# A change to a kernel

A Trainium2 kernel in raw Bass. Each change is traced through the code before it is run; then its result is given, and at the end why.

## The inputs

From the reference program:

~~~python
D_MODEL = 1024
BATCH = 1
SEQ = 512
DEPTH = 1
GRID_W = 64
NA_HEADS = 8
NA_HEAD_DIM = 64
NA_WIDTH = NA_HEADS * NA_HEAD_DIM
WIN_H_MAX = 8
WIN_W = 16
GLA_HEADS = 4
GLA_DK = 64
GLA_DV = 128
GLA_KEY_WIDTH = GLA_HEADS * GLA_DK
GLA_VAL_WIDTH = GLA_HEADS * GLA_DV
GLA_GATE_RANK = 16
GLA_GATE_NORMALIZER = 16.0
GLA_CHUNK = 64
MIX_WIDTH = NA_WIDTH + GLA_VAL_WIDTH
IN_SIZES = (NA_WIDTH, NA_WIDTH, NA_WIDTH, GLA_KEY_WIDTH, GLA_KEY_WIDTH, GLA_VAL_WIDTH, GLA_VAL_WIDTH, GLA_GATE_RANK, GLA_GATE_RANK)
IN_PROJ_WIDTH = sum(IN_SIZES)
N_GROUPS = 4
EXPERTS_PER_GROUP = 8
N_EXPERTS = N_GROUPS * EXPERTS_PER_GROUP
TOP_K_IN_GROUP = 2
D_FF_EXPERT = 512
RMS_EPS = 1e-6
kernel_name = 'hybrid_na_gla_hiermoe_encoder'
_drawn_inputs = setup_inputs
def setup_inputs(seed: int = 0) -> dict:
    key = jax.random.key(seed)
    ks = jax.random.split(key, 20)
    nrm = lambda k, shape, scale: jax.random.normal(k, shape, jnp.float32) * scale
    L = DEPTH
    return {
        'x': nrm(ks[0], (BATCH, SEQ, D_MODEL), 1.0),
        'norm_mix_g': 1.0 + nrm(ks[1], (L, D_MODEL), 0.01),
        'w_in': nrm(ks[2], (L, D_MODEL, IN_PROJ_WIDTH), D_MODEL ** -0.5),
        'w_g2_f': nrm(ks[3], (L, GLA_GATE_RANK, GLA_KEY_WIDTH), GLA_GATE_RANK ** -0.5),
        'b_g_f': nrm(ks[4], (L, GLA_KEY_WIDTH), 0.1),
        'w_g2_b': nrm(ks[5], (L, GLA_GATE_RANK, GLA_KEY_WIDTH), GLA_GATE_RANK ** -0.5),
        'b_g_b': nrm(ks[6], (L, GLA_KEY_WIDTH), 0.1),
        'gla_norm_g': 1.0 + nrm(ks[7], (L, GLA_DV), 0.01),
        'rpb': nrm(ks[8], (L, NA_HEADS, 2 * WIN_H_MAX - 1, 2 * WIN_W - 1), 0.02),
        'w_out': nrm(ks[9], (L, MIX_WIDTH, D_MODEL), MIX_WIDTH ** -0.5),
        'norm_ffn_g': 1.0 + nrm(ks[10], (L, D_MODEL), 0.01),
        'w_grp': nrm(ks[11], (L, D_MODEL, N_GROUPS), D_MODEL ** -0.5),
        'b_grp': nrm(ks[12], (L, N_GROUPS), 0.01),
        'w_exp': nrm(ks[13], (L, D_MODEL, N_EXPERTS), D_MODEL ** -0.5),
        'b_exp': nrm(ks[14], (L, N_EXPERTS), 0.01),
        'w_gate': nrm(ks[15], (L, N_EXPERTS, D_MODEL, D_FF_EXPERT), D_MODEL ** -0.5),
        'w_up': nrm(ks[16], (L, N_EXPERTS, D_MODEL, D_FF_EXPERT), D_MODEL ** -0.5),
        'w_down': nrm(ks[17], (L, N_EXPERTS, D_FF_EXPERT, D_MODEL), D_FF_EXPERT ** -0.5),
        'final_norm_g': 1.0 + nrm(ks[18], (D_MODEL,), 0.01),
    }
def setup_inputs(seed=0):
    import zlib
    import numpy as np
    out = dict(_drawn_inputs(seed))
    spreads = {}
    factors = {'norm_mix_g': 2.865,
     'b_g_f': 2.755,
     'gla_norm_g': 6.659,
     'rpb': 8.0,
     'norm_ffn_g': 3.817,
     'b_grp': 5.223,
     'b_exp': 5.499,
     'final_norm_g': 5.814}
    for name, (base, spread) in spreads.items():
        noise = np.random.default_rng([zlib.crc32(name.encode()), seed]).standard_normal(out[name].shape)
        drawn = base * np.exp(spread * noise) if base else spread * noise
        out[name] = __import__('jax').numpy.asarray(drawn.astype(out[name].dtype))
    for name, factor in factors.items():
        out[name] = (out[name] * factor).astype(out[name].dtype)
    return out
~~~

## The kernel

This version passes the check below. Parts that the changes do not touch are left out, as marked.

~~~python
from contextlib import ExitStack
import concourse.bass as bass
from concourse import mybir
ALU = mybir.AluOpType
ACT = mybir.ActivationFunctionType
AX = mybir.AxisListType
F32 = mybir.dt.float32
BF16 = mybir.dt.bfloat16
U32 = mybir.dt.uint32
I32 = mybir.dt.int32
P = 128
D = 1024
T = 512
TT = T // P
KC = D // P
# ... lines 16 to 18 left out
NA_HEADS, NA_DIM = 8, 64
# ... lines 20 to 23 left out
NKEY = KEY_W * ROWS
# ... lines 25 to 35 left out
EXPERTS = GROUPS * PER_GROUP
FF = 512
FC = FF // P
SLOTS = 64
RING = 3
UNITS = 11
SETS = 4
LAST = EXPERTS - 1
PIECES = 4
HALVED = range(25, LAST)
EPS = 1e-6
# ... lines 47 to 49 left out
UNIT_BANKS = 2
GV_UNITS = range(1, 5)
# ... lines 52 to 60 stand in the diff
def landed(e, of_halved, of_3):
    return sum(of_halved if n in HALVED else of_3 if n == 3 else 16 for n in range(e % SETS, e + 1, SETS))
def ff_chunk(k):
    return slice(256 * (k // 2) + k % 2, 256 * (k // 2) + 256, 2)
def words(kib):
    return int(kib * 256)
def mixer_and_moe(nc, x, x_T, rpb, w_in, w_g2, b_g, gla_g, g_mix, w_out, g_ffn_T, w_r, b_r, w_gate, w_up, w_down, g_fin,
                  c_small, c_mask, c_scan, c_tok, out, limit=SLOTS):
    with ExitStack() as ctx:
        arena = ctx.enter_context(nc.sbuf_tensor("arena", [P, words(219)], F32))
        pbank = [ctx.enter_context(nc.psum_tensor(f"bank{i}", [P, 512], F32)) for i in range(8)]
# ... lines 72 to 74 left out
        y_tok = nc.dram_tensor("y_tok", [2 * T * 2, D // 2], F32).ap()
        def sem(name):
            return ctx.enter_context(nc.semaphore(name))
        def at(kib, *shape):
            n = 1
            for s in shape:
                n *= s
            v = arena[:, words(kib):words(kib) + n]
            if len(shape) == 2:
                return v.rearrange("p (a b) -> p a b", b=shape[1])
            if len(shape) == 3:
                return v.rearrange("p (a b c) -> p a b c", b=shape[1], c=shape[2])
            return v
        hT = at(0, KC, T)
        w_buf = [at(16, KC, 512), at(32, KC, 512)]
        bias = at(48, NA_HEADS, 3, NKEY)
# ... lines 91 to 126 left out
        h2_part = [[at(179 + 6 * t + 2 * i, D // 2).bitcast(BF16).rearrange("p (k q) -> p k q", k=KC) for i in range(3)]
                   for t in range(TT)]
        junk2 = at(209, D // 2)
# ... lines 130 to 134 left out
        gfb = at(128, D)
# ... lines 136 to 138 left out
        def take(n):
            v = small[:, pos[0]:pos[0] + n]
            pos[0] += n
            return v
        ident, upper, causal, iota, iota1 = take(128), take(128), take(64), take(SLOTS), take(SLOTS)
        gmix, bg = take(8), take(4)
        b_r_sb = take(LG)
        gffn = take(KC)
        ssq, root, rstd = take(TT), take(TT), take(TT)
        dec = take(4 * NCH).rearrange("p (m n) -> p m n", m=4)
        oss, oroot, orstd = (take(16).rearrange("p (t h) -> p t h", t=TT) for _ in range(3))
        nmax, psum_, rsum = (take(32).rearrange("p (u h) -> p u h", h=2) for _ in range(3))
        ssq2 = take(2 * TT).rearrange("p (t h) -> p t h", h=2)
        root2, rstd2 = take(TT), take(TT)
# ... lines 153 to 158 stand in the diff
        def rtake(*shape):
            n = 1
# ... lines 161 to 179 left out
        hidT = at(205, 2, 2, SLOTS)
        hid = [at(206 + i, 256) for i in range(RING)]
        y_sb = [at(209 + 2 * i, 512) for i in range(RING)]
        pick = [at(215 + 0.5 * i, TT * SLOTS // 2).bitcast(BF16).rearrange("p (t s) -> p t s", t=TT)
                for i in range(RING)]
# ... lines 185 to 191 left out
        def gate_and_up(e, k, cols):
            gate = gate_unit(e)[:, k, cols]
            step = words(unit_kib[(3 * e + 1) % UNITS] - unit_kib[3 * e % UNITS])
            return bass.AP(gate.tensor, gate.offset, [gate.ap[0], [step, 2], gate.ap[-1]])
        def down_unit(e):
# ... lines 197 to 206 stand in the diff
        row_lo, row_hi = tok_c[:, 0:TT].unsqueeze(2), tok_c[:, TT:2 * TT].unsqueeze(2)
        row_odd, half_col = tok_c[:, 2 * TT:2 * TT + 1], tok_c[:, 2 * TT + 1:]
        later = extra[:, 80:84].unsqueeze(2)
        sooner = extra[:, 84:88].unsqueeze(2)
        page = extra[:, 88:96].rearrange("p (t k) -> p t k", k=2)
        by_slot = [at(207 + 0.5 * k, TT * SLOTS // 2).bitcast(BF16).rearrange("p (t s) -> p t s", t=TT) for k in range(2)]
        by_expert = [at(208 + 1.25 * k, TT * 5 * EXPERTS // 2).bitcast(BF16).rearrange("p (t a e) -> p t a e", t=TT, a=5)
                     for k in range(2)]
# ... lines 215 to 220 stand in the diff
        g_sil = at(132, FF)
        g_hid = at(134, FF)
        g_hidT = at(136, FC, P)
        g_cw = at(138, TT, EXPERTS)
        g_col = at(139, TT, 1)
# ... lines 226 to 231 left out
        sumsq_done, ms_done, root_done, rstd_done = sem("sumsq_done"), sem("ms_done"), sem("root_done"), sem("rstd_done")
# ... lines 233 to 247 left out
        s_done, s_added, nmax_done = sem("s_done"), sem("s_added"), sem("nmax_done")
        exp_done, rsum_done, p_scaled = sem("exp_done"), sem("rsum_done"), sem("p_scaled")
# ... lines 250 to 256 stand in the diff
        route_step, cdiff_done, cexp_done = sem("route_step"), sem("cdiff_done"), sem("cexp_done")
        first_picked, picked = sem("first_picked"), sem("picked")
# ... lines 259 to 262 left out
        last_gu_in, last_d_in = [sem(f"last_gu_in{i}") for i in range(PIECES)], [sem(f"last_d_in{i}") for i in range(2)]
        y_stored = [sem(f"y_stored{i}") for i in range(RING)]
        xt_done, xt_evicted, gu_done, sil_done = sem("xt_done"), sem("xt_evicted"), sem("gu_done"), sem("sil_done")
        hid_done, ht_done, ht_evicted, d_done, y_evicted = (sem("hid_done"), sem("ht_done"), sem("ht_evicted"),
                                                            sem("d_done"), sem("y_evicted"))
# ... lines 268 to 274 stand in the diff
            sem("a_T"), sem("a_copied"), sem("a_w"), sem("a_gu"), sem("a_sil"), sem("a_hid"), sem("a_d"), sem("a_acc"),
            sem("a_cw"))
        x_d = x.rearrange("b (t p) d -> (b t) p d", p=P)
        out_d = out.rearrange("b (t p) d -> (b t) p d", p=P)
# ... lines 279 to 286 left out
        halves = [slice(0, KC // 2), slice(KC // 2, KC)]
        all_k = slice(0, KC)
# ... lines 289 to 292 left out
        def _(sp):
# ... lines 294 to 350 left out
            def load_over_residual(t):
# ... lines 352 to 354 left out
                sp.wait_ge(sumsq_done, TT + 2 * (t + 1))
# ... lines 356 to 381 left out
            sp.wait_ge(d_done, LAST - 3)
            for part in range(PIECES):
                ks = slice(part * KC // PIECES, (part + 1) * KC // PIECES)
                sp.dma_start(gate_unit(LAST)[:, ks], wg_d[LAST][:, ks]).then_inc(last_gu_in[part], 16)
                sp.dma_start(up_unit(LAST)[:, ks], wu_d[LAST][:, ks]).then_inc(last_gu_in[part], 16)
            sp.wait_ge(gu_done, LAST - 2)
            for h in range(2):
                sp.dma_start(down_unit(LAST)[:, 2 * h:2 * h + 2].rearrange("p c d -> p (c d)"),
                             wd_d[LAST][:, h]).then_inc(last_d_in[h], 16)
            sp.wait_ge(d_done, EXPERTS - 2)
            sp.dma_start(gfb, g_fin.broadcast_to((P, D))).then_inc(gf_in, 16)
            for i in range(RING):
                sp.wait_ge(y_stored[i], 16 * len(range(i, LAST, RING)))
            for t in range(TT):
                for k in (1, 0):
                    sp.dma_start(got[k][:, t], y_tok_d[k, t]).then_inc(pages_in[t], 16)
            sp.wait_ge(most_done, 1)
            general = sp.value_load(most[0:1, 0:1], min_val=0, max_val=T)
            with sp.If(general > limit):
                sp.wait_ge(d_done, EXPERTS)
                with sp.Fori(0, EXPERTS) as e:
                    sp.wait_ge(a_acc, TT * 2 * e + 1)
# ... lines 404 to 416 stand in the diff
        @block.tensor
        def _(pe):
# ... lines 419 to 689 left out
            def pick_rows(e, t0, t1):
# ... lines 691 to 694 left out
                for t in range(t0, t1):
                    if e == 0:
                        pe.wait_ge(parts_done, 2 * (t + 1))
                    for k in range(KC):
                        for i in range(3):
                            mm = pe.matmul(pbank[3][:, k * SLOTS:(k + 1) * SLOTS], h2_part[t][i][:, k], pick[e % RING][:, t],
# ... lines 701 to 703 left out
            def last_hot_T():
                pe.wait_ge(picked, EXPERTS)
                for t in range(TT):
                    mm = pe.transpose(pbank[3][:, t * P:(t + 1) * P], last_hot[:, t], ident)
                mm.then_inc(xt_done, 1)
            def residual_rows(t, half):
                for i in range(3):
# ... lines 711 to 716 stand in the diff
                    if e not in HALVED:
                        pe.wait_ge(wu_in[e % SETS], landed(e, 32, 32))
# ... lines 719 to 733 stand in the diff
                            pe.matmul(both[:, 0], xT[:, k], gate_unit(e)[:, k, cols], start=(k == 0), stop=False)
                            mm = pe.matmul(both[:, 1], xT[:, k], up_unit(e)[:, k, cols], start=False, stop=(k == KC - 1))
# ... lines 736 to 738 left out
            def hidden_T(e):
                pe.wait_ge(hid_done, e + 1)
                pe.nop(nofuse=True)
                for cc in range(2):
                    mm = pe.transpose(pbank[4][:, cc * P:(cc + 1) * P], hid[e % RING][:, cc:256:2], ident)
                mm.then_inc(ht_done, 1)
            def down(e):
                pe.wait_ge(ht_evicted, e + 1)
                if e < LAST:
                    pe.wait_ge(wd_in[e % SETS], landed(e, 16, 32))
                for kc in range(FC):
# ... lines 750 to 756 stand in the diff
            def destinations():
                pe.wait_ge(rows_split, 1)
# ... lines 759 to 780 left out
            def later_rows(t):
                pe.wait_ge(pages_in[t], 32)
                for half in range(2):
                    pe.matmul(pbank[SHARE_BANK[2 * t + half]][:], later_diag[:, t], got[1][:, t, half * 512:(half + 1) * 512],
                              start=False, stop=False)
            def last_rows(t):
                for half in range(2):
                    rows = slice(64 * half, 64 * half + 64)
                    pe.matmul(pbank[SHARE_BANK[2 * t + half]][:], last_pick[rows, t], y_sb[LAST % RING][rows],
                              start=False, stop=True).then_inc(share_done, 1)
            for e in range(EXPERTS):
                gate_up(e)
                if e == 0:
# ... lines 794 to 821 stand in the diff
                for t in range(TT):
                    for g in range(2):
                        if 2 * t + g >= 1:
                            pe.wait_ge(a_copied, 2 * t + g)
                        for k in range(4):
                            for i in range(3):
                                mm = pe.matmul(pbank[0][:, k * P:(k + 1) * P], h2_part[t][i][:, 4 * g + k], ident_b,
# ... lines 829 to 831 left out
                with pe.Fori(0, EXPERTS) as e:
                    pe.wait_ge(a_w, 48 * e + 48)
                    for t in range(TT):
                        c = TT * e + t
                        for g in range(2):
                            for k in range(KC):
                                mm = pe.matmul(pbank[1 + g][:], g_hT[t][:, k], (up_unit(LAST) if g else gate_unit(LAST))[:, k],
# ... lines 839 to 842 left out
                        for k in range(FC):
                            mm = pe.transpose(pbank[3][:, k * P:(k + 1) * P], g_hid[:, ff_chunk(k)], ident)
# ... lines 845 to 853 left out
        def _(act):
            def scaled_copy(dst, src, scale):
                return nc.scalar.activation(dst, src, ACT.Identity, scale=scale)
            for t in range(TT):
                act.wait_ge(x_in_sb[t], 16)
                nc.scalar.activation(junk[:, t], x1[:, t], ACT.Square, accum_out=ssq[:, t:t + 1]).then_inc(sumsq_done, 1)
                act.wait_ge(ms_done, t + 1)
                nc.scalar.activation(root[:, t:t + 1], ssq[:, t:t + 1], ACT.Sqrt).then_inc(root_done, 1)
# ... lines 862 to 866 left out
            for m in range(4):
                act.wait_ge(gates_done, m + 1)
                nc.scalar.activation(gz[:, m], pbank[6 + m % 2][:], ACT.Identity, bias=bg[:, m:m + 1]).then_inc(z_done, 1)
# ... lines 870 to 872 left out
            nc.scalar.activation(gE, gd, ACT.Exp, scale=-1.0).then_inc(soft_step, 1)
            act.wait_ge(soft_step, 2)
            nc.scalar.activation(gd, gE, ACT.Ln, bias=1.0).then_inc(soft_step, 1)
            act.wait_ge(rstd_done, TT)
# ... lines 877 to 883 left out
            nc.scalar.activation(gE, gd, ACT.Exp, scale=1.0 / 16).then_inc(decay_exps, 1)
            nc.scalar.activation(gz, gd, ACT.Exp, scale=-1.0 / 16).then_inc(decay_exps, 1)
            act.wait_ge(d3_done, 2)
            act.wait_ge(q_rel_done, 1)
            nc.scalar.activation(gE, gd, ACT.Exp, scale=1.0 / 16).then_inc(decay_exps, 1)
            gbn = gb.rearrange("p m (n i) -> p m n i", i=CHUNK)
            nc.scalar.activation(dec[:, 0:2], gbn[:, 0:2, :, CHUNK - 1], ACT.Exp, scale=1.0 / 16).then_inc(decay_exps, 1)
            nc.scalar.activation(dec[:, 2:4], gbn[:, 2:4, :, 0], ACT.Exp, scale=1.0 / 16).then_inc(decay_exps, 1)
            gla_q_evict(3)
            act.wait_ge(k_rel_done, 1)
            nc.scalar.activation(gz, gb, ACT.Exp, scale=1.0 / 16).then_inc(decay_exps, 1)
            act.wait_ge(bias_done, 3 * NA_HEADS)
            for t in range(TT):
                act.wait_ge(unit_done, 10 + t)
                nc.scalar.copy(rg[:, t], pbank[(9 + t) % 2][:])
                nc.scalar.activation(r_exp[:, t], pbank[(9 + t) % 2][:], ACT.Exp, scale=-1.0).then_inc(unit_evicted, 1)
# ... lines 900 to 911 left out
            for m in range(4):
                act.wait_ge(unit_done, 14 + m)
                nc.scalar.activation(na_q[:, m].rearrange("p (w r) -> p w r", r=ROWS),
                                     pbank[(13 + m) % 2][:].rearrange("p (r w) -> p w r", w=GRID_W),
                                     ACT.Identity, scale=NA_DIM ** -0.5).then_inc(unit_evicted, 1)
# ... lines 917 to 931 left out
            nc.scalar.activation(oroot, oss, ACT.Sqrt).then_inc(oroot_done, 1)
# ... lines 933 to 965 left out
            def square(t, half):
                act.wait_ge(x1_done, 2 * t + half + 1)
                act.wait_ge(sumsq_done, TT + 2 * t + half)
                nc.scalar.activation(junk2, x1[:, t, half * 512:(half + 1) * 512], ACT.Square, scale=D ** -0.5,
                                     accum_out=ssq2[:, t, half:half + 1]).then_inc(sumsq_done, 1)
            def square_root(t):
                act.wait_ge(ms_done, TT + t + 1)
                nc.scalar.activation(root2[:, t:t + 1], ssq2[:, t, 0:1], ACT.Sqrt).then_inc(root_done, 1)
# ... lines 974 to 1020 left out
            nc.scalar.activation(oroot[:, 0, 0:1], oss[:, 0, 0:1], ACT.Silu)
            def silu(e):
# ... lines 1023 to 1038 stand in the diff
            general = act.value_load(most[0:1, 0:1], min_val=0, max_val=T)
            with act.If(general > limit):
# ... lines 1041 to 1046 left out
                with act.Fori(0, EXPERTS) as e:
                    for t in range(TT):
                        c = TT * e + t
                        act.wait_ge(a_gu, c + 1)
                        nc.scalar.activation(g_sil, pbank[1][:], ACT.Silu, scale=rstd2[:, t:t + 1]).then_inc(a_sil, 1)
                        act.wait_ge(a_T, c + 2 * TT + 1)
                        nc.scalar.copy(g_hidT.rearrange("p a b -> p (a b)"), pbank[3][:]).then_inc(a_copied, 1)
# ... lines 1054 to 1070 stand in the diff
                    nc.vector.tensor_scalar(gx[:, k], x_raw[:, k], gmix[:, k:k + 1], None, ALU.mult).then_inc(gx_done, 1)
            dve.wait_ge(lr_in, 32)
            for t in range(TT):
                dve.wait_ge(sumsq_done, t + 1)
                nc.vector.tensor_scalar(ssq[:, t:t + 1], ssq[:, t:t + 1], 1.0 / D, EPS, ALU.mult, ALU.add).then_inc(ms_done, 1)
                dve.wait_ge(root_done, t + 1)
                nc.vector.reciprocal(rstd[:, t:t + 1], root[:, t:t + 1]).then_inc(rstd_done, 1)
                dve.wait_ge(rstd_done, t + 1)
                nc.vector.tensor_scalar(rstd_diag[:, t], ident, rstd[:, t:t + 1], None, ALU.mult).then_inc(diag_done, 1)
# ... lines 1080 to 1083 left out
            tt(lr, pbank[0][:], rstd_row, ALU.mult).then_inc(unit_evicted, 1)
# ... lines 1085 to 1090 left out
            for m in range(4):
                src, dst = (gz[:, m], gb[:, m]) if m < 2 else (gz[:, m, ::-1], gb[:, m, ::-1])
                nc.vector.tensor_tensor_scan(dst, scan_keep, src, 0.0, ALU.mult, ALU.add).then_inc(scan_done, 1)
# ... lines 1094 to 1109 left out
            tt(per_dir(q_rel), per_dir(gE), same_dirs(gq), ALU.mult).then_inc(q_rel_done, 1)
# ... lines 1111 to 1115 left out
            tt(per_dir(q_exp), per_dir(gz), same_dirs(gq), ALU.mult).then_inc(q_exp_done, 1)
            for t in range(TT):
                dve.wait_ge(unit_evicted, 10 + t)
                nc.vector.tensor_scalar(r_exp[:, t], r_exp[:, t], 1.0, None, ALU.add).then_inc(r_step, 1)
# ... lines 1120 to 1122 left out
                tt(rg[:, t], rg[:, t], r_exp[:, t], ALU.mult).then_inc(r_step, 1)
# ... lines 1124 to 1126 left out
                tt(rv, rv, gain, ALU.mult).then_inc(rg_done, 1)
# ... lines 1128 to 1135 left out
            for s in range(NCH - 1):
# ... lines 1137 to 1139 left out
                for d in range(2):
                    n, nxt = (s, s + 1) if d == 0 else (NCH - 1 - s, NCH - 2 - s)
                    for hp in range(HP):
# ... lines 1143 to 1146 left out
                        else:
                            nc.vector.scalar_tensor_tensor(s_prev[:, m, nxt], s_prev[:, m, n], dec[:, m, n:n + 1], new,
                                                           ALU.mult, ALU.add).then_inc(state_used, 1)
            dve.wait_ge(oss_done, 16)
            nc.vector.tensor_scalar(oss, oss, 1.0 / DV, EPS, ALU.mult, ALU.add).then_inc(o_norm_step, 1)
# ... lines 1152 to 1173 left out
            tt(wr_sb, wr_sb, gffn.unsqueeze(2).broadcast_to((P, KC, LG)), ALU.mult).then_inc(router_ready, 1)
            dve.wait_ge(bias_done, 3 * NA_HEADS)
            def scale_probs(u):
# ... lines 1177 to 1179 left out
                tt(probs[u % 4], probs[u % 4], rsum[:, u].unsqueeze(2).broadcast_to((P, 2, NKEY)), ALU.mult).then_inc(p_scaled, 1)
            for i in range(NU + 5):
# ... lines 1182 to 1186 left out
                if i % 2 == 0 and i >= 6:
# ... lines 1188 to 1190 left out
                    tt(xv, xv, pbank[GLA_BANK[j]][:], ALU.add).then_inc(og_added, 1)
                if i < NU:
# ... lines 1193 to 1196 left out
                    for par in range(2):
                        tt(probs[i % 4][:, par], pbank[2 + 2 * (i % 2) + par][:, 0:NKEY], bias[:, 2 * pair + par, BIAS_VAR[b]],
                           ALU.add).then_inc(s_added, 1)
# ... lines 1200 to 1208 left out
            def route_groups(t0, t1):
                dve.wait_ge(lg_done, t1)
                for t in range(t0, t1):
                    nc.vector.scalar_tensor_tensor(lg[:, t], pbank[6 + t % 2][:, 0:LG], rstd2[:, t:t + 1], b_r_sb, ALU.mult,
                                                   ALU.add).then_inc(lg_evicted, 1)
# ... lines 1214 to 1220 left out
            def route_experts(t0, t1):
# ... lines 1222 to 1240 left out
                tt(both_b[:, ts], hot[0][:, ts], hot[1][:, ts], ALU.add).then_inc(both_done, n)
# ... lines 1242 to 1249 left out
            def split_rstd():
                tt(gexp, lg[:, :, 0:GROUPS], gtop[:, :, 0:1].broadcast_to((P, TT, GROUPS)), ALU.subtract).then_inc(cdiff_done, 1)
                tt(ediff, etop[:, :, 1:2], etop[:, :, 0:1], ALU.subtract).then_inc(cdiff_done, 1)
# ... lines 1253 to 1259 left out
            def residual(t, half):
                dve.wait_ge(wo_done, 2 * t + half + 1)
                xv = x1[:, t, half * 512:(half + 1) * 512]
                tt(xv, xv, pbank[2 * (t % 2) + half][:], ALU.add).then_inc(x1_done, 1)
            def mean_square(t):
                dve.wait_ge(sumsq_done, TT + 2 * (t + 1))
                nc.vector.scalar_tensor_tensor(ssq2[:, t, 0:1], ssq2[:, t, 0:1], EPS, ssq2[:, t, 1:2], ALU.add,
                                               ALU.add).then_inc(ms_done, 1)
            def inverse_root(t):
                dve.wait_ge(root_done, TT + t + 1)
                nc.vector.reciprocal(rstd2[:, t:t + 1], root2[:, t:t + 1]).then_inc(rstd_done, 1)
# ... lines 1271 to 1322 left out
            def slots_and_weights():
# ... lines 1324 to 1326 left out
                for k in range(2):
                    tt(by_slot[k], iota1.unsqueeze(1).broadcast_to((P, TT, SLOTS)),
                       rank[:, :, k:k + 1].broadcast_to((P, TT, SLOTS)), ALU.is_equal)
                    for i in range(3):
                        tt(by_expert[k][:, :, 2 + i], hot[k], rstd_part[i].unsqueeze(2).broadcast_to((P, TT, EXPERTS)), ALU.mult)
                    nc.vector.tensor_scalar(by_expert[k][:, :, 1], hot[k], row_odd, None, ALU.mult)
                tt(later, eid[:, :, 0:1], eid[:, :, 1:2], ALU.is_gt)
                then(tt(sooner, eid[:, :, 0:1], eid[:, :, 1:2], ALU.is_lt))
                nc.vector.scalar_tensor_tensor(page[:, :, 0:1], later, float(2 * T // 256), row_lo, ALU.mult, ALU.add)
                then(nc.vector.scalar_tensor_tensor(page[:, :, 1:2], later, float(-2 * T // 256), row_hi, ALU.mult, ALU.add))
                for k in range(2):
                    m = tt(by_expert[k][:, :, 0], hot[k], page[:, :, k:k + 1].broadcast_to((P, TT, EXPERTS)), ALU.mult)
# ... lines 1339 to 1341 left out
            def weights():
                dve.wait_ge(cexp_done, 1)
                then(nc.vector.tensor_reduce(gsum, gexp, AX.X, ALU.add))
                dve.wait_ge(cexp_done, 2)
                then(nc.vector.tensor_scalar(eden, eexp, 1.0, None, ALU.add))
                then(tt(eden, eden, gsum, ALU.mult))
                then(nc.vector.reciprocal(comb[:, :, 0:1], eden))
                then(tt(comb[:, :, 1:2], comb[:, :, 0:1], eexp, ALU.mult))
                tt(part, comb, later.broadcast_to((P, TT, 2)), ALU.mult)
                then(tt(comb_by, comb, sooner.broadcast_to((P, TT, 2)), ALU.mult))
                tt(comb_by[:, :, 0:1], comb_by[:, :, 0:1], part[:, :, 1:2], ALU.add)
                then(tt(comb_by[:, :, 1:2], comb_by[:, :, 1:2], part[:, :, 0:1], ALU.add))
            def rows_T_evict(e):
                dve.wait_ge(xt_done, e + 1)
                tt(xT, pbank[3][:].rearrange("p (k t) -> p k t", k=KC), gffn.unsqueeze(2).broadcast_to((P, KC, SLOTS)),
# ... lines 1357 to 1375 stand in the diff
                                                       ALU.is_equal, ALU.mult)
# ... lines 1377 to 1382 stand in the diff
                nc.vector.tensor_reduce(rstd_slot, pbank[7][:, 2 * EXPERTS:5 * EXPERTS].rearrange("p (i e) -> p e i", i=3), AX.X,
                                        ALU.add).then_inc(rows_joined, 1)
                nc.vector.scalar_tensor_tensor(tab_f, pbank[7][:, 0:EXPERTS], 256.0, half_col.broadcast_to((P, EXPERTS)),
                                               ALU.mult, ALU.add).then_inc(rows_joined, 1)
                dve.wait_ge(rows_joined, 2)
                tt(tab_f, tab_f, pbank[7][:, EXPERTS:2 * EXPERTS], ALU.add).then_inc(rows_joined, 1)
# ... lines 1389 to 1391 left out
            for e in range(EXPERTS):
                if 1 <= e < LAST:
# ... lines 1394 to 1397 left out
                if e < LAST:
                    rows_T_evict(e + 1)
# ... lines 1400 to 1414 stand in the diff
            with dve.If(general > limit):
                dve.wait_ge(d_done, EXPERTS)
                for t in range(TT):
                    x2_by_chunk = x2[:, t].rearrange("p (k q) -> p k q", k=KC)
                    nc.vector.tensor_scalar(g_cw[:, t], hot[0][:, t], comb[:, t, 0:1], None, ALU.mult).then_inc(a_cw, 1)
                    tt(x2_by_chunk, h2_part[t][0], h2_part[t][1], ALU.add).then_inc(a_cw, 1)
                    dve.wait_ge(a_cw, 4 * t + 2)
                    nc.vector.scalar_tensor_tensor(g_cw[:, t], hot[1][:, t], comb[:, t, 1:2], g_cw[:, t], ALU.mult,
                                                   ALU.add).then_inc(a_cw, 1)
                    tt(x2_by_chunk, x2_by_chunk, h2_part[t][2], ALU.add).then_inc(a_cw, 1)
                dve.wait_ge(a_cw, 4 * TT)
                nc.vector.tensor_copy(x2[:, 0, 0:1], x2[:, 0, 0:1]).then_inc(a_acc, 1)
                with dve.Fori(0, EXPERTS) as e:
                    dve.wait_ge(a_acc, 2 * TT * e + 1)
                    nc.vector.tensor_copy(g_col, g_cw[:, :, bass.ds(e, 1)]).then_inc(a_col, 1)
                    dve.wait_ge(a_col, e + 1)
                    for t in range(TT):
# ... lines 1432 to 1436 left out
                        for hf in range(2):
                            acc = x2[:, t, hf * 512:(hf + 1) * 512]
                            nc.vector.scalar_tensor_tensor(acc, pbank[4 + hf][:], g_col[:, t], acc, ALU.mult,
                                                           ALU.add).then_inc(a_acc, 1)
# ... lines 1441 to 1459 stand in the diff
            for k in range(KC):
                nc.gpsimd.tensor_tensor(hT[:, k], gx[:, k], rstd_row, ALU.mult).then_inc(hT_done, 1)
            pool.wait_ge(bias_in, 16 * NA_HEADS + 16)
            for h in range(NA_HEADS):
                for v in range(3):
# ... lines 1465 to 1467 left out
                    nc.gpsimd.tensor_tensor(bias[:, h, v].rearrange("p (j r) -> p j r", r=ROWS), run,
                                            mask[:, v].rearrange("p (j r) -> p j r", r=ROWS), ALU.add).then_inc(bias_done, 1)
# ... lines 1470 to 1493 left out
            for e in range(LAST):
                pool.wait_ge(y_evicted, e + 1)
# ... lines 1496 to 1504 stand in the diff
    c[:, 0:128] = np.eye(P)
# ... lines 1506 to 1562 left out
~~~

## The check

Each version is built for the chip and then run in the instruction-level simulator with its race detector on. The run must end, and the outputs must be finite and agree with the reference within bounds. A version can fail by a data race, a semaphore race, a deadlock, NaN or inf, wrong values, a read of memory that it has not written, or a refusal by the build. The simulator fills memory that was never written with NaN and refuses most reads of bytes that still belong to an earlier tile.

## Change 1, to the kernel above

~~~diff
--- before.py
+++ after.py
@@ -52,9 +52,10 @@
 X_PIECES = [(0, 1), (1, 2), (2, 4), (4, 6), (6, 8)]
 LR_TURN = 3
 GLA_BANK = [0] * 6 + [2, 3]
-POOL_TILES = 2
+GATE_BANK, DOWN_BANK = [0, 1], [5, 6]
+MIXED = 1
 Y_BANK = [7, 1]
-SHARE_BANK = [0, 2, 5, 7, 3, 4, 1, 6]
+SHARE_BANK = [2, 7, 0, 5, 3, 1, 4, 6]
 IN_NQ, IN_NK, IN_NV, IN_GQK, IN_GV, IN_GR, IN_LR = 0, 512, 1024, 1536, 2048, 2560, 3072
 def unit_bank(n):
     return 2 + n - GV_UNITS[0] if n in GV_UNITS else n % UNIT_BANKS
@@ -153,6 +154,7 @@
         ssq3, root3, rstd3 = take(TT), take(TT), take(TT)
         comb = take(2 * TT).rearrange("p (t k) -> p t k", k=2)
         most = take(1).bitcast(I32)
+        eps = take(1)
         assert pos[0] <= 768
         rt = at(211, 768)
         rpos = [0]
@@ -197,10 +199,9 @@
             return at(unit_kib[(3 * e + 2) % UNITS], FC, D)
         got = [at(0, TT, D), at(16, TT, D)]
         last_hot, last_pick, later_diag = at(132, TT, P), at(134, TT, P), at(136, TT, P)
-        ident_b = at(140, P // 2).bitcast(BF16)
         res = at(163, TT, D)
         x2 = at(144, TT, D)
-        junk3 = at(32, TT, D)
+        junk3, x2g = at(32, TT, D), at(48, TT, D)
         extra = at(218, 256)
         tab_f, tab_u = extra[:, 0:32], extra[:, 32:64].bitcast(U32)
         tok_c = extra[:, 64:64 + 2 * TT + 2]
@@ -215,6 +216,7 @@
         rstd_slot = extra[:, 112:112 + EXPERTS]
         rstd_part = [extra[:, 144 + 2 * i:146 + 2 * i].bitcast(BF16) for i in range(3)]
         rstd_rest = [extra[:, 152 + 4 * i:156 + 4 * i] for i in range(2)]
+        ident_b = extra[:, 160:160 + P // 2].bitcast(BF16)
         comb_by = extra[:, 96:104].rearrange("p (t k) -> p t k", k=2)
         part = extra[:, 104:112].rearrange("p (t k) -> p t k", k=2)
         g_hT = [at(64 + 4 * t, KC, P) for t in range(TT)]
@@ -250,7 +252,7 @@
         pT_done, pT_evicted, pv_done, yn_evicted = sem("pT_done"), sem("pT_evicted"), sem("pv_done"), sem("yn_evicted")
         wout_in, g2_in, gf_in = sem("wout_in"), sem("g2_in"), sem("gf_in")
         wo_done, x1_done = sem("wo_done"), sem("x1_done")
-        xr_done, res_pool = sem("xr_done"), sem("res_pool")
+        x2g_done, res_act = sem("x2g_done"), sem("res_act")
         lg_evicted, gu_half_done = sem("lg_evicted"), sem("gu_half_done")
         hi_done, rest_done, mid_done, parts_done = sem("hi_done"), sem("rest_done"), sem("mid_done"), sem("parts_done")
         h2T_done, h2T_act, h2T_vec, lg_done = sem("h2T_done"), sem("h2T_act"), sem("h2T_vec"), sem("lg_done")
@@ -268,7 +270,7 @@
         pages_in, page_cleared = [sem(f"pages_in{t}") for t in range(TT)], sem("page_cleared")
         last_picked, share_done = sem("last_picked"), sem("share_done")
         rows_split, rows_summed, rows_joined, dest_done = sem("rows_split"), sem("rows_summed"), sem("rows_joined"), sem("dest_done")
-        x2_done = sem("x2_done")
+        x2_done, mix_step = sem("x2_done"), sem("mix_step")
         res_done, out_stored = sem("res_done"), sem("out_stored")
         a_col = sem("a_col")
         a_T, a_copied, a_w, a_gu, a_sil, a_hid, a_d, a_acc, a_cw = (
@@ -404,13 +406,14 @@
                     sp.dma_start(gate_unit(LAST), wg_d[e]).then_inc(a_w, 16)
                     sp.dma_start(up_unit(LAST), wu_d[e]).then_inc(a_w, 16)
                     sp.dma_start(down_unit(LAST).rearrange("p (h c) d -> p h (c d)", h=2), wd_d[e]).then_inc(a_w, 16)
-            for t in range(TT):
-                if t < POOL_TILES:
-                    sp.wait_ge(res_pool, t + 1)
-                else:
-                    sp.wait_ge(res_done, t + 1 - POOL_TILES)
+            for t in range(TT - 1):
+                sp.wait_ge(res_act, t + 1)
                 sp.dma_start(out_d[t], res[:, t]).then_inc(out_stored, 16)
-            sp.wait_ge(out_stored, 16 * TT)
+            for half in range(2):
+                cols = slice(half * 512, (half + 1) * 512)
+                sp.wait_ge(res_done, half + 1)
+                sp.dma_start(out_d[TT - 1][:, cols], res[:, TT - 1, cols]).then_inc(out_stored, 16)
+            sp.wait_ge(out_stored, 16 * (TT + 1))
             sp.wait_ge(page_cleared, 16)
             for t in range(TT):
                 sp.wait_ge(pages_in[t], 32)
@@ -711,6 +714,10 @@
                     pe.matmul(pbank[SHARE_BANK[2 * t + half]][:], ident_b,
                               h2_part[t][i][:, halves[half]].rearrange("p k q -> p (k q)"), start=(i == 0), stop=False)
             def gate_up(e):
+                if e in (LAST - 2, LAST - 1):
+                    residual_rows(0, e - LAST + 2)
+                if e == LAST:
+                    residual_rows(1, 0)
                 pe.wait_ge(xt_evicted, e + 1)
                 if e < LAST:
                     pe.wait_ge(wg_in[e % SETS], landed(e, 32, 64))
@@ -719,15 +726,19 @@
                 for k in range(KC):
                     if e in HALVED and k == KC // 2:
                         pe.wait_ge(wu_in[e % SETS], landed(e, 32, 32))
-                    if e == LAST and k == KC - KC // PIECES:
+                    if e == LAST and k == 2:
+                        pe.wait_ge(y_evicted, LAST)
+                        residual_rows(1, 1)
+                    if e == LAST and k == 4:
                         last_hot_T()
-                        for half in range(2):
-                            residual_rows(0, half)
+                    if e == LAST and k == 6:
+                        pe.wait_ge(last_picked, 1)
+                        residual_rows(2, 0)
                     if e == LAST and k % (KC // PIECES) == 0:
                         pe.wait_ge(last_gu_in[k // (KC // PIECES)], 32)
                     for half in range(2):
                         cols = slice(half * 256, (half + 1) * 256)
-                        both = pbank[e % RING][64 * half:64 * half + 64, :].rearrange("p (g f) -> p g f", g=2)
+                        both = pbank[GATE_BANK[e % 2]][64 * half:64 * half + 64, :].rearrange("p (g f) -> p g f", g=2)
                         if not wrapped(e):
                             mm = pe.matmul(both, xT[:, k], gate_and_up(e, k, cols), start=(k == 0), stop=(k == KC - 1))
                         else:
@@ -750,7 +761,7 @@
                     if e == LAST and kc % 2 == 0:
                         pe.wait_ge(last_d_in[kc // 2], 16)
                     for half in range(2):
-                        mm = pe.matmul(pbank[5 + e % RING][64 * half:64 * half + 64, :], hidT[:, kc % 2, kc // 2],
+                        mm = pe.matmul(pbank[DOWN_BANK[e % 2]][64 * half:64 * half + 64, :], hidT[:, kc % 2, kc // 2],
                                        down_unit(e)[:, kc, half * 512:(half + 1) * 512],
                                        start=(kc == 0), stop=(kc == FC - 1))
                 mm.then_inc(d_done, 1)
@@ -794,28 +805,23 @@
                     destinations()
                 if e < LAST:
                     pick_rows(e + 1, 0, TT - 1)
-                if e == LAST:
-                    pe.wait_ge(y_evicted, LAST)
-                    residual_rows(1, 0)
                 hidden_T(e)
                 if e == LAST:
-                    residual_rows(1, 1)
+                    residual_rows(2, 1)
                 if e < LAST:
                     pick_rows(e + 1, TT - 1, TT)
                 if e == 2:
                     pe.wait_ge(rows_joined, 3)
                 down(e)
-            pe.wait_ge(last_picked, 1)
-            for half in range(2):
-                residual_rows(2, half)
+            later_rows(0)
+            residual_rows(3, 0)
             pe.wait_ge(y_evicted, EXPERTS)
-            for half in range(2):
-                residual_rows(3, half)
-            later_rows(0)
-            for t in range(TT):
+            last_rows(0)
+            residual_rows(3, 1)
+            last_rows(1)
+            for t in range(2, TT):
+                later_rows(t)
                 last_rows(t)
-                if t + 1 < TT:
-                    later_rows(t + 1)
             pe.wait_ge(most_done, 1)
             general = pe.value_load(most[0:1, 0:1], min_val=0, max_val=T)
             with pe.If(general > limit):
@@ -1023,16 +1029,16 @@
                 act.wait_ge(gu_done, e + 1)
                 if e == 0:
                     act.wait_ge(rows_joined, 1)
-                nc.scalar.activation(hid[e % RING], pbank[e % RING][:, 0:256], ACT.Silu,
+                nc.scalar.activation(hid[e % RING], pbank[GATE_BANK[e % 2]][:, 0:256], ACT.Silu,
                                      scale=rstd_slot[:, e:e + 1]).then_inc(sil_done, 1)
             def hidden_T_evict(e):
                 act.wait_ge(ht_done, e + 1)
                 nc.scalar.copy(hidT.rearrange("p c h t -> p (c h t)"), pbank[4][:, 0:256]).then_inc(ht_evicted, 1)
             for e in range(EXPERTS):
-                silu(e)
                 if e == LAST:
                     act.wait_ge(xt_done, EXPERTS + 1)
                     nc.scalar.copy(last_pick.rearrange("p t q -> p (t q)"), pbank[3][:]).then_inc(last_picked, 1)
+                silu(e)
                 hidden_T_evict(e)
             nc.scalar.activation(oroot[:, 0, 0:1], oss[:, 0, 0:1], ACT.Sqrt)
             act.wait_ge(most_done, 1)
@@ -1054,17 +1060,18 @@
             for t in range(TT):
                 act.wait_ge(x2_done, 2 * (t + 1))
                 nc.scalar.activation(junk3[:, t], x2[:, t], ACT.Square, accum_out=ssq3[:, t:t + 1]).then_inc(sumsq_done, 1)
-                act.wait_ge(ms_done, 2 * TT + t + 1)
-                nc.scalar.activation(root3[:, t:t + 1], ssq3[:, t:t + 1], ACT.Sqrt).then_inc(root_done, 1)
-                if t < POOL_TILES:
-                    act.wait_ge(rstd_done, 2 * TT + t + 1)
-                    act.wait_ge(sumsq_done, 3 * TT + t + 1)
-                    nc.scalar.activation(junk3[:, t], x2[:, t], ACT.Identity, scale=rstd3[:, t:t + 1]).then_inc(xr_done, 1)
+                act.wait_ge(sumsq_done, 3 * TT + t + 1)
+                nc.scalar.activation(root3[:, t:t + 1], ssq3[:, t:t + 1], ACT.Sqrt, scale=1.0 / D, bias=eps).then_inc(root_done, 1)
+                if t >= 1:
+                    act.wait_ge(rstd_done, 2 * TT + t)
+                    act.wait_ge(x2g_done, t)
+                    nc.scalar.activation(res[:, t - 1], x2g[:, t - 1], ACT.Identity, scale=rstd3[:, t - 1:t]).then_inc(res_act, 1)
         @block.vector
         def _(dve):
             def tt(out_, a, b, op):
                 return nc.vector.tensor_tensor(out_, a, b, op)
             nc.vector.memset(ones_f, 1.0)
+            nc.vector.memset(eps, EPS)
             for c, (k0, k1) in enumerate(X_PIECES):
                 dve.wait_ge(xw_in[c], 48 if c == 0 else 32)
                 for k in range(k0, k1):
@@ -1357,19 +1364,17 @@
                    ALU.mult).then_inc(xt_evicted, 1)
             def hidden(e):
                 dve.wait_ge(sil_done, e + 1)
-                nc.vector.scalar_tensor_tensor(hid[e % RING], pbank[e % RING][:, 256:512], rstd_slot[:, e:e + 1], hid[e % RING],
+                nc.vector.scalar_tensor_tensor(hid[e % RING], pbank[GATE_BANK[e % 2]][:, 256:512], rstd_slot[:, e:e + 1], hid[e % RING],
                                                ALU.mult, ALU.mult).then_inc(hid_done, 1)
             def y_evict(e):
                 dve.wait_ge(d_done, e + 1)
                 if e >= RING:
                     dve.wait_ge(y_stored[e % RING], 16 * (e // RING))
-                nc.vector.tensor_copy(y_sb[e % RING], pbank[5 + e % RING][:]).then_inc(y_evicted, 1)
+                nc.vector.tensor_copy(y_sb[e % RING], pbank[DOWN_BANK[e % 2]][:]).then_inc(y_evicted, 1)
             def last_one_hots():
                 slots_twice = iota1.unsqueeze(1).broadcast_to((P, 2, SLOTS))
                 for t in range(TT):
                     w = comb_by[:, t, 1:2]
-                    if t == 0:
-                        nc.vector.tensor_copy(ident_b, ident)
                     nc.vector.tensor_scalar(later_diag[:, t], ident, w, None, ALU.mult)
                     m = nc.vector.scalar_tensor_tensor(last_hot[:, t].rearrange("p (h s) -> p h s", h=2), slots_twice,
                                                        code[:, t, LAST:], w.unsqueeze(1).broadcast_to((P, 2, SLOTS)),
@@ -1377,6 +1382,7 @@
                 m.then_inc(picked, 1)
             rows_T_evict(0)
             slots_and_weights()
+            nc.vector.tensor_copy(ident_b, ident)
             pick_slots(1)
             def join_destinations():
                 dve.wait_ge(rows_summed, 1)
@@ -1400,15 +1406,19 @@
                 if e == LAST - 1:
                     last_one_hots()
                 y_evict(e)
-            def final_norm(t):
-                dve.wait_ge(sumsq_done, 3 * TT + t + 1)
-                nc.vector.tensor_scalar(ssq3[:, t:t + 1], ssq3[:, t:t + 1], 1.0 / D, EPS, ALU.mult, ALU.add).then_inc(ms_done, 1)
+            def final_root(t):
                 dve.wait_ge(root_done, 2 * TT + t + 1)
                 nc.vector.reciprocal(rstd3[:, t:t + 1], root3[:, t:t + 1]).then_inc(rstd_done, 1)
-                dve.wait_ge(rstd_done, 2 * TT + t + 1)
-                if t >= POOL_TILES:
-                    nc.vector.scalar_tensor_tensor(res[:, t], x2[:, t], rstd3[:, t:t + 1], gfb, ALU.mult,
-                                                   ALU.mult).then_inc(res_done, 1)
+            def last_tile():
+                t = TT - 1
+                dve.wait_ge(x2_done, 2 * TT)
+                tt(x2g[:, t], x2[:, t], gfb, ALU.mult).then_inc(mix_step, 1)
+                final_root(t)
+                dve.wait_ge(rstd_done, 3 * TT)
+                dve.wait_ge(mix_step, 3)
+                for half in range(2):
+                    cols = slice(half * 512, (half + 1) * 512)
+                    nc.vector.tensor_scalar(res[:, t, cols], x2g[:, t, cols], rstd3[:, t:t + 1], None, ALU.mult).then_inc(res_done, 1)
             dve.wait_ge(gf_in, 16)
             dve.wait_ge(most_done, 1)
             general = dve.value_load(most[0:1, 0:1], min_val=0, max_val=T)
@@ -1441,19 +1451,39 @@
                 dve.wait_ge(a_acc, 2 * TT * EXPERTS + 1)
                 for t in range(TT):
                     nc.vector.tensor_copy(x2[:, t, 0:1], x2[:, t, 0:1]).then_inc(x2_done, 2)
-                for t in range(TT):
-                    final_norm(t)
+                dve.wait_ge(x2_done, 2 * TT)
+                nc.vector.memset(g_col, 0.0).then_inc(mix_step, 2)
+                dve.wait_ge(mix_step, 2)
+                for t in range(TT - 1):
+                    final_root(t)
+                last_tile()
             with dve.If(general < limit + 1):
-                for t in range(TT):
+                def add_up(t):
                     dve.wait_ge(pages_in[t], 32)
                     for half in range(2):
                         cols = slice(half * 512, (half + 1) * 512)
                         dve.wait_ge(share_done, 2 * t + half + 1)
-                        nc.vector.scalar_tensor_tensor(x2[:, t, cols], got[0][:, t, cols], comb_by[:, t, 0:1],
-                                                       pbank[SHARE_BANK[2 * t + half]][:], ALU.mult, ALU.add).then_inc(x2_done, 1)
-                    if t >= 1:
-                        final_norm(t - 1)
-                final_norm(TT - 1)
+                        rest_of_it = pbank[SHARE_BANK[2 * t + half]][:]
+                        if t == MIXED:
+                            tt(x2[:, t, cols], got[0][:, t, cols], rest_of_it, ALU.add).then_inc(x2_done, 1)
+                        else:
+                            nc.vector.scalar_tensor_tensor(x2[:, t, cols], got[0][:, t, cols], comb_by[:, t, 0:1], rest_of_it,
+                                                           ALU.mult, ALU.add).then_inc(x2_done, 1)
+                dve.wait_ge(pages_in[MIXED], 32)
+                nc.vector.tensor_scalar(got[1][:, MIXED], got[1][:, MIXED], comb_by[:, MIXED, 1:2], None,
+                                        ALU.mult).then_inc(mix_step, 1)
+                dve.wait_ge(mix_step, 1)
+                nc.vector.scalar_tensor_tensor(got[0][:, MIXED], got[0][:, MIXED], comb_by[:, MIXED, 0:1], got[1][:, MIXED],
+                                               ALU.mult, ALU.add).then_inc(mix_step, 1)
+                add_up(0)
+                dve.wait_ge(mix_step, 2)
+                add_up(1)
+                final_root(0)
+                add_up(2)
+                final_root(1)
+                add_up(3)
+                final_root(2)
+                last_tile()
         @block.gpsimd
         def _(pool):
             pool.wait_ge(row_copied, 1)
@@ -1496,9 +1526,9 @@
                 nc.gpsimd.indirect_dma_start(y_tok, bass.IndirectOffsetOnAxis(ap=tab_u[:, e:e + 1], axis=0), y_sb[e % RING], None,
                                              bounds_check=last_row, oob_is_err=False).then_inc(y_stored[e % RING], 16)
             pool.wait_ge(gf_in, 16)
-            for t in range(POOL_TILES):
-                pool.wait_ge(xr_done, t + 1)
-                nc.gpsimd.tensor_tensor(res[:, t], junk3[:, t], gfb, ALU.mult).then_inc(res_pool, 1)
+            for t in range(TT - 1):
+                pool.wait_ge(x2_done, 2 * (t + 1))
+                nc.gpsimd.tensor_tensor(x2g[:, t], x2[:, t], gfb, ALU.mult).then_inc(x2g_done, 1)
 def constants():
     import numpy as np
     c = np.zeros((P, 448), np.float32)
~~~

### Trace

1. The diff, hunk by hunk.
- Constants: `GATE_BANK [0, 1]`, `DOWN_BANK [5, 6]`, `MIXED = 1`, new `SHARE_BANK = [2, 7, 0, 5, 3, 1, 4, 6]`; `POOL_TILES` goes.
- Buffers: `eps` in `small`; `x2g` at 48 KiB; `ident_b` moves from 140 KiB to `extra[:, 160:224]`.
- Semaphores: `x2g_done`, `res_act` replace `xr_done`, `res_pool`; `mix_step` is new.
- SP: three whole tiles after `res_act`, the last in halves after `res_done`, total 16 * 5.
- PE: residual matmuls move into `gate_up(29..31)`; gate and down use two banks each; the tail is reordered and `later_rows(1)` goes.
- ACT: the `last_pick` copy precedes `silu(31)`; the final loop uses `bias=eps` and writes `res` for tiles 0 to 2.
- DVE: `eps` memset, bank indices, early `ident_b`, `final_root`, `last_tile`, and the mixing of `got` for tile 1.
- Pool: `x2g = x2 * gfb` for tiles 0 to 2.

2. Gate banks, two instead of three. Can `gate_up(e)` overwrite a bank still read for e-2? PE runs `hidden_T(e-1)` first, which has `pe.wait_ge(hid_done, e)`. For e=2 that is `hid_done` 2, so `hidden(0)` and, through `sil_done`, `silu(0)` have read bank 0. For e=31, bank 1 was last read by expert 29. Closed by `hid_done`.

3. Down banks. `down(e)` has no visible `y_evicted` wait, so what orders it after `y_evict(e-2)`? `hidden(e)` must sit in the left-out lines 1394 to 1397, at the head of trip e, so it follows `y_evict(e-1)` in the DVE queue. `down(e)` follows `hidden_T(e)`, which waits for `hid_done` e+1. The Trainium skill calls the VectorE queue strict FIFO, with the next op not starting until the pipe empties. At e=2 bank 5 was read by `y_evict(0)`, two evictions back. Closed.

4. Residuals before expert 31.
- `gate_up(29)`: `residual_rows(0, 0)` into bank 2. No expert uses bank 2 now, and its mixer readers are many expert trips back.
- `gate_up(30)`: `residual_rows(0, 1)` into bank 7. Its last readers are the `rows_joined` steps, and PE waited `rows_joined` 3 at e=2.
- `gate_up(31)`: `residual_rows(1, 0)` into bank 0, gate bank of expert 30; `hidden_T(30)` waited `hid_done` 31.

These open groups stay alone in their banks: experts now touch 0, 1, 3, 4, 5, 6, and bank 0 is no longer a gate bank once e=31 uses bank 1. A `start` clears only its own bank, by the Trainium skill's page on PSUM.

5. Inside `gate_up(31)`, accumulating in bank 1.
- k=2: `pe.wait_ge(y_evicted, LAST)` is 31, the eviction of expert 30 from bank 5; then `residual_rows(1, 1)` writes bank 5. Can this wait hang? `y_evict(30)` needs `d_done` 31, given by `down(30)` already issued, and `y_stored[0]` 160, the ten stores 0, 3, ..., 27. Neither needs expert 31.
- k=4: `last_hot_T` waits `picked` 32; `last_one_hots` runs before `y_evict(30)`, so it has issued. It writes bank 3, whose expert-31 rows were read before `xt_evicted` 32, waited at the top.
- k=6: `last_picked` 1 comes from ACT, which waits `xt_done` 33. ACT performs the copy before `silu(31)`; had it stayed after `silu(31)` there would be a cycle, but the hunk moves it. Then `residual_rows(2, 0)` writes bank 3 after its reader is done.

No deadlock. The residuals go to other banks than bank 1, so the gate group is intact.

6. The tail.
- `residual_rows(2, 1)` into bank 1 follows `hidden_T(31)`, so `hid_done` 32 holds.
- `later_rows(0)` adds to banks 2 and 7 after `pages_in[0]` 32. SP loads these after stores of experts 0 to 30 only, so nothing waits on expert 31's output.
- `residual_rows(3, 0)` into bank 4 follows `down(31)`, which waited `ht_evicted` 32.
- `y_evicted` 32 then precedes `last_rows(0)` (reads `y_sb[1]`) and `residual_rows(3, 1)` into bank 6, the down bank of expert 31.
- `last_rows` for t = 0, 1, 2, 3 give `share_done` 1..8 in order, matching `2 * t + half + 1`.

All eight banks of `SHARE_BANK` are distinct, so DVE reading one tile's bank does not meet PE's next.

7. `ident_b`. Writer: DVE `tensor_copy(ident_b, ident)` after `slots_and_weights()`. First PE read is at e=29, behind many `hid_done` waits in DVE order. Does it overlap? Visible `extra` fields end at 160 (`rstd_rest[1]` is 156:160); 160 + 64 = 224 of 256. Lines 226 to 231 are left out and may hold other views; nothing printed collides. The general path's matmuls of `h2_part` read the same name.

8. `eps` in `small`: printed takes add to 448 + 12 + 40 + 8 + 12 + 32 + 48 + 96 + 8 + 8 + 12 + 8 + 1 + 1 = 734, under 768. The constants are 448 wide, so their load does not reach it. DVE's memset is ordered before the final square root by the chain of DVE semaphores. `bias` as a [P, 1] operand is the form already used with `bg`.

9. Tile 1 by DVE. After `pages_in[1]` 32, `got[1]` is scaled by `comb_by[:, 1, 1:2]` (`mix_step` 1, waited), then `got[0]` becomes `got[0]*comb + got[1]` (`mix_step` 2, waited before `add_up(1)`). PE no longer reads `got[1][:, 1]`, since the loop starts at t=2 and only `later_rows(0)` precedes it. Bank 0/5 holds residual plus last rows; the sum matches the old formula, as `later_diag` carried the same weight `comb_by[:, t, 1:2]`. Only one tensor input is in PSUM.

10. Final norm counts. `sumsq_done` stands at 4 + 8 = 12; ACT waits 12 + t + 1, its own increments. `root_done` is 8 + t + 1, `rstd_done` 8 + t + 1.
- ACT t=1 waits `rstd_done` 9: `final_root(0)` follows `add_up(1)`, needing `root_done` 9 from ACT t=0. Runs.
- t=2: `final_root(1)` follows `add_up(2)`. Runs.
- t=3: `x2_done` 8 comes from `add_up(3)`; the square root is issued before the `rstd_done` 11 wait; `final_root(2)` needs only t=2.
- `last_tile`: `x2_done` 8, product to `mix_step` 3, `root_done` 12, `rstd_done` 12, then both halves.

`res_act` reaches 3, `res_done` 2, `out_stored` 80: SP's waits match.

11. The general branch: `mix_step` gets 2 from the memset of `g_col`, waited, then 3 in `last_tile`; `x2_done` reaches 8 by twos. `g_col`'s readers were waited through `a_acc`. Pool and ACT use the same counts.

12. `x2g` at 48 to 64 KiB. Could a weight unit there still be read? The map `unit_kib` is left out. Its writers wait `x2_done`, which follows `share_done`, which PE issues after every normal expert matmul. In the general branch LAST's weights are finished by the final `a_acc`. `got` ends at 32, `junk3` at 48, `g_hT` starts at 64. Pool's operands are all SBUF, and ACT waits `x2g_done` t before reading tile t-1.

13. Weighing. No step leaves a fault. The riskiest new access is the residual into live expert banks during expert 31, closed by `pe.wait_ge(y_evicted, LAST)`, `hid_done` and `last_picked`. What remains unseen is any hidden view in `extra` beyond word 160, and the exact place of `hidden(e)` on DVE. The forecast is a pass.

Verdict before the run: it passes the check (chance of passing: 88 in 100).

### Result

The version passed the check.

## Why change 1 passed

A near version failed with a data race:

~~~text
RaceCondition: Single-core race (core 0)
READ(arena) without proper synchronization with prior op WRITE(arena) which is DVE instruction #457, but this READ is only synchronized with DVE instructions through #455.
[cut]
~~~

From that version to this one:

~~~diff
--- before.py
+++ after.py
@@ -1412,4 +1412,5 @@
             def last_tile():
                 t = TT - 1
+                dve.wait_ge(x2_done, 2 * TT)
                 tt(x2g[:, t], x2[:, t], gfb, ALU.mult).then_inc(mix_step, 1)
                 final_root(t)
~~~

The easiest place to break was `last_tile`. On DVE, `add_up(3)` writes `x2[:, 3]` in two halves, each `.then_inc(x2_done, 1)`, and `last_tile` then reads all of it in `tt(x2g[:, t], x2[:, t], gfb, ALU.mult)`. Writer and reader sit on the same engine, with only `final_root(2)` between them, and its `rstd3` work does not order that pair. `dve.wait_ge(x2_done, 2 * TT)` does: DVE alone increments `x2_done`, two per tile, so 8 means that both halves of tile 3 have completed.

The near version lacks exactly this line. Its message reports a READ of `arena` against a WRITE by DVE instruction #457, with the reader synchronized with DVE only through #455. The printed part does not name the pair, but the two versions differ only in this wait, which stands right before that `tt` and counts only writes of `x2`. The pair is therefore a write of a half of `x2[:, 3]` and that `tt`.

The rule is a Bass rule that the checker enforces: program order on one engine does not make a read after write safe. The Trainium skill's VectorE page agrees for the chip: the DRAIN does not make a same-engine read-after-write safe, though it measured one intervening DVE op as removing the stale read. The near version has such ops in between, so its harm on a chip is not run.

The trace in hindsight. Step 10 decided it, listing the `last_tile` wait "`x2_done` 8, product to `mix_step` 3", but only as a count; it did not say that the wait orders DVE against its own writes.

Step 3 closes on queue order, "strict FIFO, with the next op not starting until the pipe empties", and leaves out that the same VectorE page lets an op that is not held start earlier. Its pair is a DVE read before a PE write, so the read-after-write warning does not touch it. It also rests on the left-out place of `hidden(e)`. The pass settles the bank 5 and 6 reuse for the simulator.

Step 8's 734 recounts. Steps 7 and 12 rested on left-out views and on `unit_kib`; the pass settles those overlaps in the simulator. Step 13 ranked the bank reuse as riskiest, while the near version broke at the `x2` read.

To carry over. When a change gives one DVE instruction a tile that earlier DVE instructions wrote, look for a wait or an explicit drain that covers all those writes, here the wait for `x2_done` at `2 * TT`, before the read.
